# A change to a kernel

A Trainium2 kernel in Tile. Each change is traced through the code before it is run; then its result is given, and at the end why.

## The inputs

From the reference program:

~~~python
D_MODEL = 2048
BATCH = 1
SEQ = 256
DEPTH = 2
MIX_WIDTH = D_MODEL
GLA_HEADS = 8
GLA_DV = (MIX_WIDTH // 2) // GLA_HEADS
GLA_DK = GLA_DV // 2
GLA_GATE_RANK = 16
GLA_GATE_TAU = 16.0
GLA_CHUNK = 64
SB_HEADS = 8
SB_DH = (MIX_WIDTH // 2) // SB_HEADS
SB_BLOCK = 128
D_FF = 4 * D_MODEL
EPS = 1e-6
COL_SIZES = (
    GLA_HEADS * GLA_DK,
    GLA_HEADS * GLA_DK,
    GLA_HEADS * GLA_DV,
    GLA_HEADS * GLA_DV,
    GLA_GATE_RANK,
    SB_HEADS * SB_DH,
    SB_HEADS * SB_DH,
    SB_HEADS * SB_DH,
)
D_IN = sum(COL_SIZES)
COL_SPLITS = tuple(int(v) for v in np.cumsum(COL_SIZES)[:-1])
kernel_name = "hybrid_gla_stickbreaking_parallel_heads"
_drawn_inputs = setup_inputs
def setup_inputs(seed: int = 0) -> dict:
    key = jax.random.key(seed)
    ks = jax.random.split(key, 16)
    f32 = jnp.float32
    nrm = lambda k, shape, s: jax.random.normal(k, shape, f32) * s
    gain = lambda k, shape: 1.0 + 0.02 * jax.random.normal(k, shape, f32)
    return {
        "x": jax.random.normal(ks[0], (BATCH, SEQ, D_MODEL), f32),
        "attn_norm": gain(ks[1], (DEPTH, D_MODEL)),
        "w_in": nrm(ks[2], (DEPTH, D_MODEL, D_IN), D_MODEL ** -0.5),
        "w_gate_up": nrm(ks[3], (DEPTH, GLA_GATE_RANK, GLA_HEADS * GLA_DK), GLA_GATE_RANK ** -0.5),
        "b_gate": nrm(ks[4], (DEPTH, GLA_HEADS * GLA_DK), 0.1),
        "gla_out_norm": gain(ks[5], (DEPTH, GLA_DV)),
        "sb_q_norm": gain(ks[6], (DEPTH, SB_DH)),
        "sb_k_norm": gain(ks[7], (DEPTH, SB_DH)),
        "sb_out_norm": gain(ks[8], (DEPTH, SB_DH)),
        "w_o": nrm(ks[9], (DEPTH, MIX_WIDTH, D_MODEL), MIX_WIDTH ** -0.5),
        "mlp_norm": gain(ks[10], (DEPTH, D_MODEL)),
        "w_up": nrm(ks[11], (DEPTH, D_MODEL, D_FF), D_MODEL ** -0.5),
        "w_down": nrm(ks[12], (DEPTH, D_FF, D_MODEL), D_FF ** -0.5),
    }
def setup_inputs(seed=0):
    import zlib
    import numpy as np
    out = dict(_drawn_inputs(seed))
    spreads = {}
    factors = {'b_gate': 2.973,
     'gla_out_norm': 6.064,
     'sb_q_norm': 7.746,
     'sb_k_norm': 8.0,
     'sb_out_norm': 3.82}
    for name, (base, spread) in spreads.items():
        noise = np.random.default_rng([zlib.crc32(name.encode()), seed]).standard_normal(out[name].shape)
        drawn = base * np.exp(spread * noise) if base else spread * noise
        out[name] = __import__('jax').numpy.asarray(drawn.astype(out[name].dtype))
    for name, factor in factors.items():
        out[name] = (out[name] * factor).astype(out[name].dtype)
    return out
~~~

## The kernel

This version passes the check below. Parts that the changes do not touch are left out, as marked.

~~~python
import heapq
import math
from contextlib import ExitStack, nullcontext
import concourse.bass as bass
import concourse.tile as tile
from concourse import mybir
from concourse._compat import with_exitstack
from concourse.masks import make_identity
F32 = mybir.dt.float32
F32R = mybir.dt.float32r
BF16 = mybir.dt.bfloat16
AF = mybir.ActivationFunctionType
ALU = mybir.AluOpType
AX = mybir.AxisListType
P = 128
EPS = 1e-6
WARM0, WARM1 = 8, 6
DEPTH = 2
D = 2048
T = 256
NT = T // P
# ... lines 22 to 24 left out
DK = 64
DV = 128
CHUNK = 64
RANK = 16
GATE_TAU = 16.0
NEG = -1e30
C_GQ, C_GK, C_GV, C_GG = 0, 512, 1024, 2048
C_LR = 3072
C_SQ, C_SK, C_SV = 3088, 4112, 5136
class Plan:
    GAP = 0.06
    class Piece:
        def __init__(self, engine, length, fn, deps, lag):
            self.engine, self.length, self.fn, self.lag = engine, length, fn, lag
            self.deps = deps
            self.users = []
            for d in deps:
                d.users.append(self)
    def __init__(self):
        self.pieces = []
    def add(self, engine, length, fn, *deps, lag=0.0):
        flat = []
        for d in deps:
            flat.extend(d if isinstance(d, (list, tuple)) else [d])
        self.pieces.append(Plan.Piece(engine, length, fn, [d for d in flat if d], lag))
        return self.pieces[-1]
    def run(self):
        t = 0.0
        for p in self.pieces:
            if p.engine == "PE":
                p.due = t
                t += p.length
# ... lines 57 to 64 stand in the diff
        order, events, count = [], [], 0
        for p in self.pieces:
            if not p.deps:
                events.append((0.0, count, p))
                count += 1
        came = set()
        while events:
            now, _, p = heapq.heappop(events)
            if p is not None:
                if p.engine in ready:
                    heapq.heappush(ready[p.engine], (p.due, count, p))
                else:
                    came.add(p)
                count += 1
            for e in free:
                if free[e] > now + 1e-9:
                    continue
                if e in ready:
                    if not ready[e]:
                        continue
                    p = heapq.heappop(ready[e])[2]
                elif line[e] and line[e][0] in came:
                    p = line[e].pop(0)
# ... lines 88 to 124 left out
):
# ... lines 126 to 131 left out
    cpool = ctx.enter_context(tc.tile_pool(name="const", bufs=1, side="right"))
    xpool = ctx.enter_context(tc.tile_pool(name="resid", bufs=1, side="right"))
    apool = ctx.enter_context(tc.tile_pool(name="acts", bufs=19))
    ppool = ctx.enter_context(tc.tile_pool(name="parts", bufs=4))
    wpool = ctx.enter_context(tc.tile_pool(name="weights", bufs=3, side="right"))
# ... lines 137 to 140 left out
    def open_scope(space, **want):
        if space in scopes:
            scopes.pop(space).close()
        es = scopes[space] = ExitStack()
        for key, bufs in want.items():
            pools[key] = es.enter_context(
                tc.tile_pool(name=nm(key), bufs=bufs, reuse_waits="tile")
# ... lines 148 to 151 left out
    bpool = ctx.enter_context(
        tc.tile_pool(name="banks", bufs=1, space=PSUM, reuse_waits="tile")
    )
    turn_of = {"ps": 0, "acc": 0}
    def bank_tile(b, name):
        return bpool.tile([P, 512], F32, tag=f"b{b}", name=nm(name))
    def ps_tile():
        turn_of["ps"] += 1
        return bank_tile(4 + (turn_of["ps"] - 1) % 4, "ps")
    def acc_tile():
# ... lines 162 to 170 stand in the diff
    def bank(m):
        return bank_tile((1, 6, 5, 7, 2, 4, 3, 8).index(m), f"m{m}_")
    open_scope("sbuf", att=1)
    def stat(n):
        return spool.tile([P, n], F32, tag=f"st{n}", name=nm("st"))
    def f32(ap):
        return ap.bitcast(F32)
    nc.scalar.preload_act_table_set("natural_log_exp_and_others")
# ... lines 179 to 200 stand in the diff
            out=tri_f, in_=tri_f, compare_op=ALU.is_ge, fill=0.0,
            base=0, pattern=[[-1, P]], channel_multiplier=1,
        )
# ... lines 204 to 222 stand in the diff
    gcol = [cpool.tile([P, NA], F32, name="gcol_a"), cpool.tile([P, NB], F32, name="gcol_b")]
    cols = {}
    def load_gains(b, srcs):
        r = 0
        graw[b] = tmp("t2", [P, P], bufs=4)[: (NA, NB)[b]]
        for key, src, n in srcs:
            nc.sync.dma_start(
                graw[b][r : r + DEPTH * n, :], src.rearrange("l (k p) -> (l k) p", p=P)
# ... lines 231 to 233 left out
    def turn_gains(b):
        n = (NA, NB)[b]
        pg = ps_tile()
        nc.tensor.transpose(pg[:, :n], graw[b], ident[:n, :n])
        return nc.vector.tensor_copy(gcol[b], pg[:, :n]).ins
    def gain(key, l, k=0):
# ... lines 240 to 247 stand in the diff
    def load_small():
        load_gains(1, (
            ("sq", sb_q_norm, 1), ("sk", sb_k_norm, 1), ("mlp", mlp_norm, KT),
# ... lines 251 to 253 left out
    def finish_small():
        turn_gains(1)
        rq, rk = cols["sq"][1], cols["sk"][1]
        nc.vector.scalar_tensor_tensor(
            gqk, gcol[1][:, rq : rq + DEPTH], 1.0 / math.sqrt(DV),
            gcol[1][:, rk : rk + DEPTH], ALU.mult, ALU.mult,
        )
    xb = [xpool.tile([P, NT, 512], F32, name=f"xb{n}") for n in range(4)]
    xv = x.rearrange("b (t p) d -> p (b t) d", p=P)
    ov = out.rearrange("b (t p) d -> p (b t) d", p=P)
    def load_x(n, parts=1):
        w = 512 // parts
        for i in range(parts):
# ... lines 267 to 269 left out
    held = []
# ... lines 271 to 283 left out
    def inv_rms_parts(ss, n, width):
        v, y, t, t2, rr = stat(n), stat(n), stat(n), stat(n), stat(n)
        def mean():
            nc.vector.tensor_scalar(v, ss, 1.0 / width, EPS, ALU.mult, ALU.add)
        def root():
            nc.scalar.activation(y, v, AF.Ln)
            nc.scalar.activation(y, y, AF.Exp, scale=-0.5)
        def step():
            nc.vector.tensor_tensor(t, y, y, ALU.mult)
            nc.vector.scalar_tensor_tensor(t2, t, -0.5, v, ALU.mult, ALU.mult)
            nc.vector.scalar_tensor_tensor(rr, t2, 1.5, y, ALU.add, ALU.mult)
        return rr, (mean, root, step)
    def inv_rms(ss, n, width):
        rr, parts = inv_rms_parts(ss, n, width)
        for part in parts:
            part()
        return rr
    class Operand:
# ... lines 302 to 306 left out
            return self.t[i]
        def parts(self, k):
            t = self.t[k // 2]
# ... lines 310 to 317 stand in the diff
        def sums():
            a11, a21, a12, a22 = (t[:, k, r * P : (r + 1) * P] for k in range(2) for r in range(2))
            e.append(tmp("e", [P, 3, P], bufs=2))
            nc.vector.tensor_tensor(e[0][:, 2, :], a21, a11, ALU.subtract)
            nc.vector.tensor_tensor(a21, a21, a22, ALU.subtract)
            nc.vector.tensor_tensor(e[0][:, 0, :], a11, a21, ALU.subtract)
# ... lines 324 to 330 stand in the diff
                nc.scalar.activation(d[:, :, 0, :], src, AF.Copy)
        def low():
            for d, src in todo:
                nc.vector.tensor_tensor(d[:, :, 1, :], src, f32(d[:, :, 0, :]), ALU.subtract)
        return sums, high, low
    def operand_parts(op, n, h2, key, l, place):
        i = 2 * n + h2
        got = []
        def turn():
            pt = place()
            for j in range(2):
                for tt in range(NT):
                    c = (2 * h2 + j) * P
                    nc.tensor.transpose(
                        pt[:, j * T + tt * P : j * T + (tt + 1) * P],
                        xb[n][:, tt, c : c + P], ident,
                    )
            got.extend((pt[:, j * T : (j + 1) * T], gain(key, l, 2 * i + j)) for j in range(2))
        def high():
            d = op.pair(i)
            for j, (src, g) in enumerate(got):
                his.append(
                    nc.scalar.activation(d[:, j, 0, :], src, AF.Copy, scale=g).ins
                )
        def low():
# ... lines 356 to 366 left out
    def norm_operand(op, n, key, l, sums=False):
        for h2 in range(2):
            turn, high, low, scaled = operand_parts(op, n, h2, key, l, ps_tile)
# ... lines 370 to 377 left out
        for tt in range(NT):
# ... lines 379 to 390 left out
        for _ in range(n):
            nc.tensor.transpose(pw[:, :P], ident, ident)
    def row_of(col):
        pb = ps_tile()
        for tt in range(NT):
# ... lines 396 to 398 left out
        row = tmp("row", [P, T], bufs=2)
        nc.vector.tensor_copy(row, pb[:, :T])
        return row
    def weight_parts(w2d, r0, c0, kt, width, fine=False, halves=1, order=lambda k: None):
        full = 2048 // kt
        raw = wpool.tile([P, kt, full], F32, tag="raw", name=nm("raw"))
        src = w2d[r0 : r0 + kt * P, c0 : c0 + width].rearrange("(k p) n -> p k n", p=P)
# ... lines 406 to 408 left out
        for s in range(2):
            hk = kt // 2
            hi = ppool.tile([P, hk, full], F32R, tag="whi", name=nm("whi"), bufs=4)
            lo = ppool.tile([P, hk, full], F32R, tag="wlo", name=nm("wlo"), bufs=4)
# ... lines 413 to 420 left out
                    newest["lo"] = nc.vector.tensor_tensor(
                        lo[:, q : q + step, :width], r, f32(h), ALU.subtract
                    ).ins
            yield hi, lo
    def unit(op, w2d, row0, c0, width, groups=(0, 1, 2, 3), hooks={}, fine=0, split=False, order=lambda i, k: None):
        acc = acc_tile()
        ng = len(groups)
        def mm(g, s, j, whi, wlo, tt):
            k = 4 * g + 2 * s + j
            first = g == groups[0] and s == 0 and j == 0
            last = g == groups[-1] and s == 1 and j == 1
# ... lines 432 to 445 left out
        for i, g in enumerate(groups):
            parts = ahead or prep(i)
            if (fine and not ahead) or (split and i == ng - 1):
                parts = list(parts)
# ... lines 450 to 465 left out
    def unit_t(op, w2d, c0):
        acc = acc_tile()
        for g in range(2):
            for s, (whi, wlo) in enumerate(weight_parts(w2d, 8 * g * P, c0, 8, 256)):
                for j in range(4):
                    k = 8 * g + 4 * s + j
                    xh, _ = op.parts(k)
# ... lines 473 to 504 left out
    def sb_qk(acc, c, nh, h0, rst, scale, dst, wait):
# ... lines 506 to 508 left out
        def part(tt):
            nc.scalar.activation(
                nat[:, tt, :w], acc[tt][:, c : c + w], AF.Copy, scale=rst[:, tt : tt + 1]
            )
            head_sums(ss[:, tt * nh : (tt + 1) * nh], nat[:, tt, :w], nh)
# ... lines 514 to 522 left out
        def turn(h):
            pt = ps_tile()
            for j in range(2):
                for tt in range(NT):
                    nc.tensor.transpose(
                        pt[:, j * T + tt * P : j * T + (tt + 1) * P],
                        nat[:, tt, (h + j) * P : (h + j + 1) * P], ident,
# ... lines 530 to 532 left out
            if scale is None:
                nc.vector.tensor_copy(d, s)
            else:
                nc.vector.tensor_scalar(d, s, scale, None, ALU.mult)
        for i, h in enumerate(range(0, nh, 2)):
            after(wait + i, lambda h=h: turn(h))
    def sb_scores(qT, kT, h):
        zA, zB = ps_tile(), ps_tile()
        for j in range(2):
            nc.tensor.matmul(
                zA[:, j * T : (j + 1) * T], kT[:, h + j, 0:P], qT[:, h + j, :],
                start=(j == 0), stop=False, skip_group_check=True,
            )
            nc.tensor.matmul(
                zB[:, j * P : (j + 1) * P], kT[:, h + j, P:T], qT[:, h + j, P:T],
                start=(j == 0), stop=False, skip_group_check=True,
            )
# ... lines 550 to 556 stand in the diff
        a = tmp("ha", [P, W], bufs=1)
        nc.scalar.activation(a[:, : 2 * T], za, AF.Abs)
        nc.scalar.activation(a[:, 2 * T :], zb, AF.Abs)
        nc.scalar.activation(a, a, AF.Exp, scale=-1.0)
# ... lines 561 to 563 left out
        sph = tmp("hh", [P, W], F32R, bufs=1)
        spl = tmp("hl", [P, W], F32R, bufs=1)
        nc.scalar.activation(sph, a, AF.Copy)
        nc.vector.tensor_tensor(spl, a, f32(sph), ALU.subtract)
        return za, zb, sph, spl
    def sb_weights(za, zb, sph, spl):
        for part in (spl, sph):
            p0, p1 = part[:, : 2 * T], part[:, 2 * T :]
# ... lines 572 to 575 left out
            ):
                nc.tensor.matmul(
                    o, lhs, rhs, start=False, stop=(part is sph), skip_group_check=True
                )
        A = tmp("hA", [P, 3 * T], bufs=1)
# ... lines 581 to 596 left out
    def norm_pair(po, o=None):
# ... lines 598 to 616 left out
        for tt in range(NT):
# ... lines 618 to 626 left out
    load_x(0, parts=2)
# ... lines 628 to 631 left out
    for l in range(DEPTH):
# ... lines 633 to 635 left out
        if l == 0:
# ... lines 637 to 648 left out
            after(2, build_constants)
# ... lines 650 to 652 left out
                hT, wl, 0, C_SV, 512, hooks=hooks, fine=1,
                order=lambda i, k: his[4 * i + (3 if i else k)] if i or k else None,
            )
            v = tmp("v4", [P, NT, 512], bufs=2)
# ... lines 657 to 663 stand in the diff
                hooks={(0, s): lambda n=2 + s: norm_operand(hT, n, "attn", l) for s in range(2)},
            )
            v = tmp("v4", [P, NT, 512], bufs=2)
            values(uv, v)
        def sb_heads(g, qT, kT, v, first):
            state = {}
            def scores(hp):
                state[hp] = sb_scores(qT, kT, 2 * hp)
                after(3, lambda: weights(hp))
            def weights(hp):
                state[hp] = sb_weights(*state[hp])
                after(1, lambda: outs(hp))
            def outs(hp):
                po = ps_tile()
                for j in range(2):
                    sb_out(po, j, state[hp], v, 2 * hp + j)
                o = norm_pair(po)
                after(3, lambda: to_operand(mixed, 4 + 2 * g + hp, o, gain("so", l)))
            for hp in range(2):
                after(first[hp], lambda hp=hp: scores(hp))
# ... lines 684 to 688 left out
        lr = tmp("lr", [P, NT, RANK], bufs=1)
        for tt in range(NT):
            nc.vector.tensor_scalar(
                lr[:, tt, :], ua[tt][:, :RANK], rst[:, tt : tt + 1], None, ALU.mult
            )
        qT = act_tile(F32)
        sb_qk(ua, RANK, 2, 0, rst, gqk[:, l : l + 1], qT, 5)
        gt = {}
        def gate_rows():
            lrT = tmp("lrT", [RANK + 1, T], bufs=1)
            nc.gpsimd.memset(lrT, 1.0)
            plr = ps_tile()
            for tt in range(NT):
                nc.tensor.transpose(plr[:RANK, tt * P : (tt + 1) * P], lr[:, tt, :], ident)
            nc.vector.tensor_copy(lrT[:RANK, :], plr[:RANK, :T])
            gt["row"] = row_of(rst)
            gt["lrT"] = lrT
        def gates(b):
            if b == 0:
                gt["e"] = [act_tile(F32) for _ in range(3)]
                gt["dec"] = tmp("dec", [P, 4, 4], bufs=1)
            eb, enb, ekd = gt["e"]
            pl = ps_tile()
# ... lines 712 to 718 stand in the diff
            nc.scalar.activation(a, pl, AF.Abs)
            nc.scalar.activation(a, a, AF.Exp, scale=-1.0)
            nc.scalar.activation(a, a, AF.Ln, bias=1.0)
            nc.vector.scalar_tensor_tensor(a, pl, 0.0, a, ALU.min, ALU.subtract)
            bc = tmp("t2", [P, 512], bufs=4)
# ... lines 724 to 730 stand in the diff
                return t[:, bs, :].rearrange("p e t -> p (e t)")
            nc.scalar.activation(fl(eb), bc, AF.Exp, scale=1.0 / GATE_TAU)
            nc.scalar.activation(fl(enb), bc, AF.Exp, scale=-1.0 / GATE_TAU)
            bc3 = bc.rearrange("p (n c) -> p n c", c=CHUNK)
            nc.vector.tensor_tensor(
                a.rearrange("p (n c) -> p n c", c=CHUNK),
                bc3[:, :, CHUNK - 1 : CHUNK].to_broadcast([P, 8, CHUNK]), bc3, ALU.subtract,
            )
            nc.scalar.activation(fl(ekd), a, AF.Exp, scale=1.0 / GATE_TAU)
            nc.gpsimd.tensor_copy(
                gt["dec"][:, bs, :],
                eb[:, bs, :].rearrange("p e (n c) -> p e n c", c=CHUNK)[:, :, :, CHUNK - 1],
            )
            rb = gt["row"].unsqueeze(1).to_broadcast([P, 2, T])
            for t in (eb, enb, ekd):
                nc.gpsimd.tensor_tensor(t[:, bs, :], t[:, bs, :], rb, ALU.mult)
# ... lines 747 to 762 left out
        dec = gt["dec"]
        qz = []
        for b in range(2):
# ... lines 766 to 769 left out
            for half in range(2):
                ps = slice(half * DK, (half + 1) * DK)
                nc.vector.scalar_tensor_tensor(
                    z[ps, :, half, :], t[ps], DK ** -0.5,
                    eb[ps, 2 * b : 2 * b + 2, :], ALU.mult, ALU.mult,
                )
            qz.append(z)
        ke, kd = act_tile(F32), act_tile(F32)
        for b in range(2):
            t = join(unit_t(hT, wl, C_GK + b * 256))
            bs = slice(2 * b, 2 * b + 2)
            nc.vector.tensor_tensor(ke[:, bs, :], t, enb[:, bs, :], ALU.mult)
            nc.vector.tensor_tensor(kd[:, bs, :], t, ekd[:, bs, :], ALU.mult)
        def turn_k(tt):
            pk = ps_tile()
            for e in range(4):
                nc.tensor.transpose(
                    pk[:, e * P : (e + 1) * P], kd[:, e, tt * P : (tt + 1) * P], ident
                )
            for half in range(2 - tt):
                ps = slice(half * CHUNK, (half + 1) * CHUNK)
                nc.vector.tensor_copy(kdz["t"][ps, 2 * tt + half, :], pk[ps, :])
        for tt in range(NT):
            after(1 + tt, lambda tt=tt: turn_k(tt))
        ons = {}
        def gla_pair(e, v, vc):
# ... lines 796 to 816 stand in the diff
                ps = slice(half * CHUNK, (half + 1) * CHUNK)
                sl = slice(n * CHUNK, (n + 1) * CHUNK)
                nc.tensor.matmul(
                    psc[ps, tt * P : (tt + 1) * P], ke[:, e, sl],
                    qz[e // 2][:, e % 2, :, sl],
                    start=(tt == 0), stop=True, skip_group_check=True,
                )
            sc = tmp("t2", [P, 512], bufs=4)
            sc3 = sc.rearrange("p (b c) -> p b c", c=P)
            for half in range(2):
                ps = slice(half * CHUNK, (half + 1) * CHUNK)
                off = slice((1 - half) * CHUNK, (2 - half) * CHUNK)
                nc.gpsimd.memset(sc3[ps, :, off], 0.0)
# ... lines 830 to 860 stand in the diff
        for g in range(2):
            v = values(unit(hT, wl, 0, C_GV + g * 512, 512), tmp("v4", [P, NT, 512], bufs=2))
            for hp in range(2):
                after(1 + 3 * hp, lambda e=2 * g + hp, v=v, c=hp * 2 * P: gla_pair(e, v, c))
        ug = unit(hT, wl, 0, C_GG, 512)
        assert not held
        open_scope("sbuf", mlp=1)
        hm = Operand()
        ssq = new_ssq()
        ssq2 = new_ssq()
# ... lines 871 to 876 stand in the diff
        def vector(dst, a, b, *deps, op=ALU.add):
            return add("DVE", V1, lambda: combine(dst(), a(), b(), op), *deps)
        units = [("g", 0, 0), ("o", 0, 0), ("o", 0, 1)]
        units += [(k, q, n2) for q in range(4) for k in ("up", "down") for n2 in range(2)]
        def pair_order(u):
            if units[u][0] != "o":
                return range(8), {j for j in range(8) if fast(j)}
            if units[u][2] == 0:
                return (4, 5, 6, 7, 0, 1, 2, 3), {0, 1}
# ... lines 886 to 898 stand in the diff
            tot = stat(NT)
            rr, (mean, root, step) = inv_rms_parts(tot, NT, D)
            def total():
                nc.vector.tensor_reduce(tot, ss, AX.X, ALU.add)
                mean()
            a = add("DVE", 0.3, total, sq)
            b = add("ACT", 0.6, root, a)
            return rr, add("DVE", 0.4, step, b)
        def made(f, got, tag_fast, first):
            box = []
            def part(k):
                if not box:
                    box.extend(f())
                box[k]()
            e = first
            if tag_fast:
                e = add("DVE", 1.25, lambda: part(0), first)
            b = add("ACT", A1 * (2 if tag_fast else 1), lambda: part(1), e)
            return add("DVE", 1.1 if tag_fast else V1, lambda: part(2), b)
        def turned(n, h2, m, op, key, ll, sums=False):
            turn, high, low, scaled = operand_parts(op, n, h2, key, ll, lambda: bank(m))
            i = 2 * n + h2
            a = add("PE", 4 * TR, turn, x_done[n], free[m])
# ... lines 922 to 930 left out
        def weights(u, i):
            kind, q, n2 = units[u]
            if kind == "g":
                src = wl[4 * i * P : (4 * i + 4) * P, C_GG + 512 : C_GG + 1024]
            elif kind == "o":
                src = w_o[l][2 * i * P : (2 * i + 2) * P, n2 * 1024 : (n2 + 1) * 1024]
            elif kind == "up":
                c0 = q * 2048 + n2 * 1024
                src = w_up[l][2 * i * P : (2 * i + 2) * P, c0 : c0 + 1024]
            else:
                r0 = q * 2048 + 2 * i * P
                src = w_down[l][r0 : r0 + 2 * P, n2 * 1024 : (n2 + 1) * 1024]
            return src.rearrange("(k p) n -> p k n", p=P)
        def load(u, i):
            box = []
            x = len(raws)
            def fn():
                if x % 4 == 0:
                    box.append(tmp("raw2", [P, 2, 1024], bufs=1))
                else:
                    box.append(wpool.tile([P, 2, 1024], F32, tag="raw", name=nm("raw")))
                dst = box[0]
                if units[u][0] == "g":
                    dst = dst.rearrange("p k (c n) -> p (k c) n", c=2)
                nc.sync.dma_start(dst, weights(u, i))
            readers = []
# ... lines 957 to 983 stand in the diff
        def steps(u, j, is_fast, r, ld, readers):
            kind, q, _ = units[u]
            op = {"g": hT_now, "o": mixed, "up": hm, "down": up.get(q)}[kind]
            def blk(k, tt, j=j):
                sl = slice(tt * P, (tt + 1) * P)
                return lambda: (op.t[j][:, k, 0, sl], op.t[j][:, k, 1, sl])
            if kind == "g":
                for s in range(2):
                    yield parts(
                        lambda s=s: r()[:, s, :].rearrange("p (c n) -> p c n", c=2),
                        readers, ld,
                    ), [(m, [(blk(k, tt, 2 * j + s), k) for k in range(2)])
                        for tt, m in enumerate((1, 6))]
# ... lines 997 to 1002 stand in the diff
                        lambda c=c: r()[:, :, c * 512 : (c + 1) * 512], readers, ld
                    ), [(m, [(blk(k, tt), k) for k in range(2)]) for tt, m in enumerate(ms)]
                return
            box = {}
            def row(k):
# ... lines 1008 to 1010 left out
            def first():
                box["13"] = tmp("ts", [P, 2, 512], bufs=1)
                ends = r().rearrange("p k (c n) -> p (k c) n", c=2)[:, ::3, :]
                combine(box["13"], ends, b12().unsqueeze(1).to_broadcast([P, 2, 512]))
            def fourth():
                box["4"] = tmp("t4", [P, 512], bufs=1)
                combine(box["4"], b12(), r()[:, 1, :512])
            t13 = add("DVE", V2, first, ld, sums13[-1] if sums13 else [])
            t2 = vector(b12, lambda: box["13"][:, 0, :], lambda: r()[:, 1, 512:], t13)
            t4 = add("DVE", V1, fourth, t2, sums4[-1] if sums4 else [])
            readers.extend((t13, t2, t4))
            sums13.append([])
            sums4.append([])
            yield parts(lambda: row(1), readers, ld), [
                (2, [(blk(1, 0), 0)]), (3, [(ext(1), 1)]),
# ... lines 1026 to 1035 left out
        def product(m, blocks, box, begin, end):
            if begin:
                banks[m] = bank(m)
            for i, (a, c) in enumerate(blocks):
                ah, al = a()
                h, lo = box["h"][:, c], box["l"][:, c]
# ... lines 1042 to 1047 left out
        def down_tail(u):
            kind, q, n2 = units[u]
            end = kind == "down" and q == 3 and l + 1 == DEPTH
# ... lines 1051 to 1076 left out
            def half(c, p):
# ... lines 1078 to 1086 left out
        def up_tail(u):
# ... lines 1088 to 1104 left out
            def half(h, p):
                box["r", h] = []
                for tt, m in enumerate(((2, 4), (3, 8))[h]):
# ... lines 1108 to 1110 left out
                    def relu(tt=tt):
                        nc.scalar.activation(
                            box[h][:, tt, :], box[h][:, tt, :], AF.Relu,
                            scale=rr[:, tt : tt + 1],
                        )
                    box["r", h].append(add("ACT", A1, relu, a, rr_done))
            def turn(h):
                _, q, n2 = units[u]
# ... lines 1119 to 1148 left out
        def gate(g):
# ... lines 1150 to 1169 left out
            for hp in range(2):
# ... lines 1171 to 1190 left out
                def high(e=e, box=box):
# ... lines 1192 to 1194 left out
                def low(e=e, box=box):
# ... lines 1196 to 1204 left out
        def turn_gated():
            g, cost, turn, a, m, e, high, low, scaled, box = turns.pop(0)
# ... lines 1207 to 1211 left out
            else:
                b = add("ACT", A1, high, p)
                done["o", 0, e] = add("DVE", 0.7, low, b)
                free[m] = [b, done["o", 0, e]]
        def gate_copies(g, src, ready):
            def copy(tt):
                if tt == 0:
                    gates_t[g] = act_tile(F32, (P, NT, 512))
                nc.scalar.activation(
                    gates_t[g][:, tt, :], src(tt), AF.Copy, scale=rst[:, tt : tt + 1]
                )
            for tt in range(NT):
                gate_done[g, tt] = add(
                    "ACT", A1, lambda tt=tt: copy(tt), ready(tt), gate_done.get((g, 0))
                )
            gate(g)
        def g_tail(p):
            gate_copies(1, lambda tt: banks[(1, 6)[tt]], lambda tt: p[(1, 6)[tt]])
            for tt, m in enumerate((1, 6)):
                free[m] = [gate_done[1, tt]]
        for m in (5, 7, 1, 6, 2, 4, 3, 8):
            free[m] = []
# ... lines 1234 to 1240 stand in the diff
                tails[u] = (up_tail if kind == "up" else down_tail)(u)
            begun, p, k = set(), {}, 0
            lasts = [j for j in order if j in quick][-1]
            for j in range(4) if kind == "g" else order:
                final = j == (3 if kind == "g" else order[-1])
                r, ld, readers = load(u, j)
                for (box, h, lo), prods in steps(u, j, j in quick, r, ld, readers):
                    ready = done.get((kind, q, j))
                    for m, blocks in prods:
# ... lines 1250 to 1265 stand in the diff
                        turn_gated()
                    if k < 2 and was and was[0] == "up":
                        tails[u - 1][2](k)
                    if k < 2 and was == ("o", 0, 0) or was == ("o", 0, 1) and k < 2:
                        n = 2 * was[2] + k
                        for h2 in range(2):
                            done["up", 0, 2 * n + h2] = turned(
                                n, h2, ((5, 7), (1, 6))[k][h2], hm, "mlp", l, sums=True
                            )
# ... lines 1275 to 1282 stand in the diff
            if kind == "g":
                g_tail(p)
            if kind == "o" and n2 == 1:
                rr, rr_done = norm_end([squares(n, ssq) for n in range(4)], ssq)
        if l + 1 < DEPTH:
            st["rst"], _ = norm_end([squares(n, ssq2) for n in range(4)], ssq2)
        with tc.manual_schedule(engines=MANUAL):
# ... lines 1290 to 1295 left out
def build(shapes):
# ... lines 1297 to 1301 left out
    for name in _INS:
        shape, dtype = shapes[name]
        args.append(
            nc.dram_tensor(
# ... lines 1306 to 1308 left out
    for i, (shape, dtype) in enumerate(_OUTS):
        dt = _mybir.dt.from_np(_np.dtype(dtype))
        args.append(nc.dram_tensor(f"out_{i}_dram", shape, dt, kind="ExternalOutput").ap())
# ... lines 1312 to 1321 left out
~~~

## The check

Each version is built for the chip and then run in the instruction-level simulator with its race detector on. The run must end, and the outputs must be finite and agree with the reference within bounds. A version can fail by a data race, a semaphore race, a deadlock, NaN or inf, wrong values, a read of memory that it has not written, or a refusal by the build. The simulator fills memory that was never written with NaN and refuses most reads of bytes that still belong to an earlier tile. Tile gives a tile its slot at its first write; tiles of one tag take their slots in the order in which the code first writes them, while other ready work may be reordered; a deadlock over slots is found when the kernel is built. The race detector takes semaphore waits and drains, with what follows from them, as order. Queue order serves between TensorE's matmuls and transposes, except in the row-tile case below; on another engine it does not order a compute instruction's write after an earlier compute instruction's read, whatever the distance. It also counts as data races, when nothing orders them, two engines on one PSUM bank and 32-partition quadrant, reads included; two matmuls from different row tiles of one tiling mode into one bank and quadrant; and two Pool instructions in which different Q7 cores both read or both write the same 16 partitions, the cores being counted from each operand's start partition. A wait on an engine's compute instruction covers its earlier compute instructions. Most reads of SBUF or PSUM bytes last written under another tensor's name are refused, padding included.

## Change 1, to the kernel above

~~~diff
--- before.py
+++ after.py
@@ -57,8 +57,8 @@
         for p in reversed(self.pieces):
             if p.engine != "PE":
                 p.due = min([u.due for u in p.users], default=t) - p.length - p.lag - self.GAP
-        line = {e: [p for p in self.pieces if p.engine == e] for e in ("PE", "SP")}
-        free = dict.fromkeys(("PE", "SP", "DVE", "ACT"), 0.0)
+        line = {e: [p for p in self.pieces if p.engine == e] for e in ("PE", "SP", "POOL")}
+        free = dict.fromkeys(("PE", "SP", "POOL", "DVE", "ACT"), 0.0)
         left = {p: len(p.deps) for p in self.pieces}
         at = dict.fromkeys(self.pieces, 0.0)
         ready = {"DVE": [], "ACT": []}
@@ -162,9 +162,12 @@
         turn_of["acc"] += 1
         b = 2 * ((turn_of["acc"] - 1) % 2)
         return [bank_tile(b, "acc"), bank_tile(b + 1, "acc")]
-    ATT = ("v4", "lr", "lrT", "ha", "hh", "hl", "hA", "on", "dec", "S", "kdz", "row", "bc")
+    ATT = ("wg", "reset", "gmask", "mask16", "v4", "lr", "lrT", "ha", "hh", "hl", "hA", "on", "dec", "S", "kdz", "row", "bc")
     MLP = ("whi5", "wlo5", "sxh", "sx", "ts", "t4", "raw2")
-    MANUAL = {mybir.EngineType.PE, mybir.EngineType.DVE, mybir.EngineType.Activation}
+    MANUAL = {
+        mybir.EngineType.PE, mybir.EngineType.DVE, mybir.EngineType.Activation,
+        mybir.EngineType.Pool,
+    }
     def tmp(tag, shape, dt=F32, bufs=2):
         pool = pools["att"] if tag in ATT else pools["mlp"] if tag in MLP else tpool
         return pool.tile(list(shape), dt, tag=tag, name=nm(tag), bufs=bufs)
@@ -179,22 +182,35 @@
     ident = cpool.tile([P, P], F32, name="ident")
     make_identity(nc, ident)
     ident16 = cpool.tile([P, P], BF16, name="ident16")
-    mask16 = cpool.tile([P, P], BF16, name="mask16")
     tri = cpool.tile([P, P], F32R, name="tri")
     nones = cpool.tile([P, P], F32R, name="nones")
-    gmask = cpool.tile([P, CHUNK], F32, name="gmask")
-    reset = cpool.tile([P, T], F32, name="reset")
     kdz = {}
-    def new_kdz():
-        kdz["t"] = tmp("kdz", [P, 3, 512], bufs=1)
-        nc.gpsimd.memset(kdz["t"], 0.0)
-    def build_constants():
-        nc.vector.tensor_copy(ident16, ident)
+    lc = {}
+    def layer_constants():
+        mask16 = lc["mask16"] = tmp("mask16", [P, P], BF16, bufs=1)
         nc.gpsimd.memset(mask16, 0.0)
         nc.gpsimd.affine_select(
             out=mask16, in_=mask16, compare_op=ALU.is_gt, fill=NEG,
             base=0, pattern=[[1, P]], channel_multiplier=-1,
         )
+        gmask = lc["gmask"] = tmp("gmask", [P, CHUNK], bufs=1)
+        nc.gpsimd.memset(gmask, 1.0)
+        for half in range(2):
+            nc.gpsimd.affine_select(
+                out=gmask[half * CHUNK : (half + 1) * CHUNK, :],
+                in_=gmask[half * CHUNK : (half + 1) * CHUNK, :],
+                compare_op=ALU.is_ge, fill=0.0,
+                base=0, pattern=[[1, CHUNK]], channel_multiplier=-1,
+            )
+        reset = lc["reset"] = tmp("reset", [P, T], bufs=1)
+        nc.gpsimd.memset(reset, 1.0)
+        nc.gpsimd.memset(
+            reset.rearrange("p (n c) -> p n c", c=CHUNK)[:, :, 0:1], 0.0
+        )
+        kdz["t"] = tmp("kdz", [P, 3, 512], bufs=1)
+        nc.gpsimd.memset(kdz["t"], 0.0)
+    def build_constants():
+        nc.vector.tensor_copy(ident16, ident)
         tri_f, nones_f = tmp("t2", [P, P], bufs=4), tmp("t2", [P, P], bufs=4)
         nc.gpsimd.memset(tri_f, -1.0)
         nc.gpsimd.affine_select(
@@ -204,19 +220,7 @@
         nc.vector.tensor_copy(tri, tri_f)
         nc.gpsimd.memset(nones_f, -1.0)
         nc.vector.tensor_copy(nones, nones_f)
-        nc.gpsimd.memset(gmask, 1.0)
-        for half in range(2):
-            nc.gpsimd.affine_select(
-                out=gmask[half * CHUNK : (half + 1) * CHUNK, :],
-                in_=gmask[half * CHUNK : (half + 1) * CHUNK, :],
-                compare_op=ALU.is_ge, fill=0.0,
-                base=0, pattern=[[1, CHUNK]], channel_multiplier=-1,
-            )
-        nc.gpsimd.memset(reset, 1.0)
-        nc.gpsimd.memset(
-            reset.rearrange("p (n c) -> p n c", c=CHUNK)[:, :, 0:1], 0.0
-        )
-        new_kdz()
+        layer_constants()
     NA = KT * DEPTH
     NB = NA + 4 * DEPTH
     graw = {}
@@ -240,8 +244,8 @@
         b, r0, n = cols[key]
         c = r0 + l * n + k
         return gcol[b][:, c : c + 1]
-    wg = cpool.tile([RANK + 1, 512], F32, name="wg")
     def load_gate_up(l):
+        wg = lc["wg"] = tmp("wg", [RANK + 1, 512], bufs=1)
         nc.sync.dma_start(wg[0:RANK], w_gate_up[l])
         nc.sync.dma_start(wg[RANK : RANK + 1], b_gate[l : l + 1, :])
     gqk = cpool.tile([P, DEPTH], F32, name="gqk")
@@ -310,8 +314,9 @@
             return t[:, k % 2, 0, :], t[:, k % 2, 1, :]
         def both(self, k):
             return self.t[k // 2][:, k % 2].rearrange("p a t -> p (a t)")
+    KINDS = "DFPFFDFP"
     def fast(i):
-        return i in (1, 3, 5)
+        return KINDS[i] == "F"
     def forms(op, i, t, tag):
         e = []
         todo = []
@@ -324,7 +329,7 @@
             nc.vector.tensor_tensor(e[0][:, 1, :], a12, e[0][:, 0, :], ALU.subtract)
         def high():
             if e:
-                op.x[i] = tmp(tag, [P, 3, 2, P], F32R, bufs=3)
+                op.x[i] = tmp(tag, [P, 3, 2, P], F32R, bufs=KINDS.count("F"))
                 todo.append((op.x[i], e[0]))
             todo.append((op.pair(i), t))
             for d, src in todo:
@@ -550,7 +555,7 @@
         for j in range(2):
             for o in (zA[:, j * T : j * T + P], zB[:, j * P : (j + 1) * P]):
                 nc.tensor.matmul(
-                    o, ident16, mask16, start=False, stop=(j == 1), skip_group_check=True
+                    o, ident16, lc["mask16"], start=False, stop=(j == 1), skip_group_check=True
                 )
         za, zb = zA, zB[:, :T]
         W = 3 * T
@@ -657,7 +662,7 @@
             after(3, lambda a=uv, b=v: values(a, b))
         else:
             open_scope("sbuf", att=1)
-            new_kdz()
+            layer_constants()
             load_gate_up(l)
             uv = unit(
                 hT, wl, 0, C_SV, 512,
@@ -712,7 +717,7 @@
             for e in range(2):
                 ee = 2 * b + e
                 nc.tensor.matmul(
-                    pl[:, e * T : (e + 1) * T], wg[:, ee * P : (ee + 1) * P], gt["lrT"],
+                    pl[:, e * T : (e + 1) * T], lc["wg"][:, ee * P : (ee + 1) * P], gt["lrT"],
                     start=(e == 0), stop=True, skip_group_check=True,
                 )
             a = tmp("t2", [P, 512], bufs=4)
@@ -724,7 +729,7 @@
             for e in range(2):
                 es = slice(e * T, (e + 1) * T)
                 nc.vector.tensor_tensor_scan(
-                    bc[:, es], reset, a[:, es], 0.0, ALU.mult, ALU.add
+                    bc[:, es], lc["reset"], a[:, es], 0.0, ALU.mult, ALU.add
                 )
             bs = slice(2 * b, 2 * b + 2)
             def fl(t):
@@ -796,21 +801,20 @@
             pu = ps_tile()
             S = tmp("S", [P, 3, P], bufs=3)
             for n in range(3):
-                u = pu[:, n * P : (n + 1) * P]
                 for half in range(2):
                     ps = slice(half * DK, (half + 1) * DK)
                     nc.tensor.matmul(
-                        u[ps, :], kdz["t"][:, n, e * P + half * DK : e * P + (half + 1) * DK],
+                        pu[ps, n * P : (n + 1) * P],
+                        kdz["t"][:, n, e * P + half * DK : e * P + (half + 1) * DK],
                         v[:, n // 2, vc + half * P : vc + (half + 1) * P],
                         start=(n == 0), stop=True, skip_group_check=True,
                     )
-                if n == 0:
-                    nc.vector.tensor_copy(S[:, 0, :], u)
-                else:
-                    nc.vector.scalar_tensor_tensor(
-                        S[:, n, :], S[:, n - 1, :], dec[:, e, n : n + 1], u,
-                        ALU.mult, ALU.add,
-                    )
+            nc.vector.tensor_copy(S[:, 0, :], pu[:, :P])
+            for n in range(1, 3):
+                nc.vector.scalar_tensor_tensor(
+                    S[:, n, :], S[:, n - 1, :], dec[:, e, n : n + 1],
+                    pu[:, n * P : (n + 1) * P], ALU.mult, ALU.add,
+                )
             psc = ps_tile()
             for n in range(4):
                 tt, half = divmod(n, 2)
@@ -830,31 +834,27 @@
                 nc.vector.tensor_tensor(
                     sc3[ps, :, ps],
                     psc[ps, : 4 * CHUNK].rearrange("p (b c) -> p b c", c=CHUNK),
-                    gmask[ps, :].unsqueeze(1).to_broadcast([CHUNK, 4, CHUNK]), ALU.mult,
+                    lc["gmask"][ps, :].unsqueeze(1).to_broadcast([CHUNK, 4, CHUNK]), ALU.mult,
                 )
             after(2, lambda: gla_out(e, v, vc, S, sc))
         def gla_out(e, v, vc, S, sc):
             po = ps_tile()
-            first = True
-            for j in range(2):
-                for tt in range(NT):
-                    o = po[:, (2 * j + tt) * P : (2 * j + tt + 1) * P]
-                    nc.tensor.matmul(
-                        o, sc[:, (2 * tt + j) * P : (2 * tt + j + 1) * P],
-                        v[:, tt, vc + j * P : vc + (j + 1) * P],
-                        start=first, stop=False, skip_group_check=True,
-                    )
-                    first = False
-                    for half in range(2):
-                        n = 2 * tt + half
-                        if n == 0:
-                            continue
-                        c0 = n * CHUNK
-                        ps = slice(half * CHUNK, (half + 1) * CHUNK)
-                        nc.tensor.matmul(
-                            o[ps, :], qz[e // 2][:, e % 2, j, c0 : c0 + CHUNK], S[:, n - 1, :],
-                            start=False, stop=(half == 1), skip_group_check=True,
-                        )
+            def block(j, tt):
+                return po[:, (2 * j + tt) * P : (2 * j + tt + 1) * P]
+            for i, (tt, j) in enumerate((tt, j) for tt in range(NT) for j in range(2)):
+                nc.tensor.matmul(
+                    block(j, tt), sc[:, (2 * tt + j) * P : (2 * tt + j + 1) * P],
+                    v[:, tt, vc + j * P : vc + (j + 1) * P],
+                    start=(i == 0), stop=False, skip_group_check=True,
+                )
+            for n, j in ((1, 0), (2, 0), (1, 1), (2, 1), (3, 0), (3, 1)):
+                tt, half = divmod(n, 2)
+                ps = slice(half * CHUNK, (half + 1) * CHUNK)
+                nc.tensor.matmul(
+                    block(j, tt)[ps, :],
+                    qz[e // 2][:, e % 2, j, n * CHUNK : (n + 1) * CHUNK], S[:, n - 1, :],
+                    start=False, stop=(half == 1), skip_group_check=True,
+                )
             if e % 2 == 0:
                 ons["t", e // 2] = act_tile(F32, (P, 2, 512))
             ons[e] = norm_pair(po, ons["t", e // 2][:, e % 2, :])
@@ -871,6 +871,7 @@
         plan = Plan()
         add = plan.add
         MM, TR, V2, V1, A2, A1 = 0.227, 0.108, 1.15, 0.61, 1.0, 0.55
+        ADD, ADD_LAG = 1.3, 4.5
         RING, RAWS = 5, 4
         def combine(dst, a, b, op=ALU.add):
             nc.vector.tensor_tensor(dst, a, b, op)
@@ -886,13 +887,12 @@
             return (4, 5, 6, 0, 7, 1, 2, 3), {0, 1}
         banks = {}
         free = {}
-        whi, wlo, raws = [], [], []
+        used, raws = [], []
         up, done = {}, {}
         x_done = {}
         for _ in range(RING):
             p = add("PE", 12 * MM, None)
-            whi.append([p])
-            wlo.append([p])
+            used.append([p])
         def squares(n, ss):
             return add("ACT", 2 * A1, lambda: norm_squares(n, ss), x_done[n])
         def norm_end(sq, ss):
@@ -957,27 +957,33 @@
             piece = add("SP", 2.9, fn, raws[x - RAWS] if x >= RAWS else [], lag=4.6)
             raws.append(readers)
             return (lambda: box[0]), piece, readers
-        def parts(src, readers, deps, n=2):
+        def parts(src, readers, deps, n=2, again=None):
             box = {}
-            i = len(whi)
+            i = len(used)
             def part(tag):
                 if i % RING == 0:
                     return tmp(tag + "5", [P, 2, 512], F32R, bufs=1)
                 return ppool.tile([P, 2, 512], F32R, tag=tag, name=nm(tag), bufs=RING - 1)
             def high():
-                box["h"] = part("whi")
+                box["h"], box["l"] = part("whi"), part("wlo")
                 nc.scalar.activation(box["h"][:, :n], src(), AF.Copy)
             def low():
-                box["l"] = part("wlo")
                 nc.vector.tensor_tensor(
                     box["l"][:, :n], src(), f32(box["h"][:, :n]), ALU.subtract
                 )
-            h = add("ACT", A2 if n == 2 else A1, high, deps, whi[i - RING], last.get("h"))
-            lo = add("DVE", V2 if n == 2 else V1, low, h, wlo[i - RING], last.get("l"))
-            last.update(h=h, l=lo)
-            whi.append([lo])
-            wlo.append([])
-            readers.extend((h, lo))
+            def negated():
+                nc.scalar.activation(box["l"], f32(box["h"]), AF.Copy, scale=-1.0)
+            def added():
+                nc.gpsimd.dma_start(box["l"], again, accum_op=ALU.add)
+            h = add("ACT", A2 if n == 2 else A1, high, deps, used[i - RING], last.get("h"))
+            last["h"] = h
+            readers.append(h)
+            if again is None:
+                lo = add("DVE", V2 if n == 2 else V1, low, h)
+                readers.append(lo)
+            else:
+                lo = add("POOL", ADD, added, add("ACT", A2, negated, h), lag=ADD_LAG)
+            used.append([lo])
             return box, h, lo
         last = {}
         sums13, sums4 = [], []
@@ -997,6 +1003,20 @@
                 return
             def ext(i):
                 return lambda: (op.x[j][:, i, 0, :], op.x[j][:, i, 1, :])
+            if kind != "o" and KINDS[j] == "D":
+                src = weights(u, j)
+                for k in range(2):
+                    made_of = parts(
+                        lambda k=k: r()[:, k, :].rearrange("p (c n) -> p c n", c=2),
+                        readers, ld, again=src[:, k, :].rearrange("p (c n) -> p c n", c=2),
+                    )
+                    if k == 0:
+                        made_of[0]["more"] = True
+                    yield made_of, [
+                        (m, [(blk(k, tt), c)])
+                        for c, ms in enumerate(((2, 4), (3, 8))) for tt, m in enumerate(ms)
+                    ]
+                return
             if not is_fast:
                 for c, ms in ((0, (2, 4)), (1, (3, 8))):
                     yield parts(
@@ -1234,7 +1254,7 @@
         hT_now, hT = hT, Operand()
         rr = rr_done = None
         gates_t, gate_done, turns, tails = {}, {}, [], {}
-        gate_copies(0, lambda tt: ug[tt], lambda tt: whi[RING - 1][0])
+        gate_copies(0, lambda tt: ug[tt], lambda tt: used[RING - 1][0])
         for u, (kind, q, n2) in enumerate(units):
             order, quick = pair_order(u)
             if kind != "g":
@@ -1250,16 +1270,17 @@
                         begin = m not in begun
                         if kind == "g":
                             end = final and k == 7
+                        elif m in (2, 4, 3, 8):
+                            end = final and "more" not in box
                         else:
-                            end = final if m in (2, 4, 3, 8) else j == lasts
+                            end = j == lasts
                         begun.add(m)
                         p[m] = add(
                             "PE", 3 * MM * len(blocks),
                             lambda a=(m, blocks, box, begin, end): product(*a),
                             h, lo, ready, free[m] if begin else [],
                         )
-                    whi[-1].append(p[m])
-                    wlo[-1].append(p[m])
+                        used[-1].append(p[m])
                     was = units[u - 1] if u else None
                     if kind == "g" and k == 4 or kind == "o" and n2 == 0 and k == 5:
                         turn_gated()
@@ -1275,8 +1296,10 @@
                     if u + 1 == len(units) and k < 2 and l + 1 < DEPTH:
                         for h2 in range(2):
                             turned(k, h2, ((5, 7), (1, 6))[k][h2], hT, "attn", l + 1)
-                    if final and kind != "g":
-                        tails[u][1](k % 2, p)
+                    if final and kind != "g" and "more" not in box:
+                        for c, m in enumerate((2, 3)):
+                            if m in [x for x, _ in prods]:
+                                tails[u][1](c, p)
                     k += 1
                 if j == lasts and kind != "g":
                     tails[u][0](p)
~~~

### Trace

1. The hunks, in diff order.
- `Plan.run`: a third in-order line and a `free` entry for "POOL".
- `ATT` gains `wg`, `reset`, `gmask`, `mask16`; `MANUAL` gains Pool.
- Four `cpool` tiles become `tmp` tiles in the att pool, made by `layer_constants` and `load_gate_up` and reached through `lc`.
- `KINDS = "DFPFFDFP"`: `fast` moves from {1,3,5} to {1,3,4,6}; `op.x` goes from 3 to 4 buffers.
- `gla_pair` and `gla_out`: VectorE's reads moved after all six matmuls in bank `pu`; matmuls reordered in bank `po`.
- `parts`: one `used` list replaces `whi`/`wlo`; an `again` path negates the high part on ScalarE and adds the weight by an accumulating Pool DMA.
- `steps`: a D branch. Unit loop: new `end`, `used` and tail conditions.

2. Layer constants. Who writes the bytes before the first read? At `l == 0`, `open_scope("sbuf", att=1)` has already run, and `after(2, build_constants)` ends with `layer_constants()`. At `l == 1`, `open_scope` precedes `layer_constants()` and `load_gate_up(l)`. Each call rebinds `lc[...]`, and `sb_scores`, `gates` and `gla_pair` fetch `lc[...]` when they run. No printed reader keeps an old name, and layer 1 does not read a layer 0 tile. The layer 0 `load_gate_up` call is on a left-out line, but `wg` only needs the att pool, opened near the top. The second memset of `reset` overlaps the first, and Tile tracks that write-after-write.

3. `gla_pair`. For n = 0, halves 0 and 1 write partitions 0-63 and 64-127 with `start=True`, each clearing its own two quadrants of the bank. For n = 1 and 2 the bits of columns 128-383 are clear, so those matmuls overwrite. All six contract over 128 partitions, so there is one row tile. DVE then reads `pu[:, :P]`, and steps n = 1, 2 read `S[:, n-1]`. Moving the reads after all six matmuls takes VectorE out of the bank between TensorE's writes. The arithmetic is unchanged.

4. `gla_out`. The i = 0 matmul, (tt 0, j 0), clears the whole bank on all quadrants. i = 1..3 go to blocks 2, 1 and 3, whose bits are clear, and overwrite. Next come n = 1, 2, 1, 2, 3, 3: n = 1 adds to tt 0 partitions 64-127, n = 2 to tt 1 partitions 0-63, n = 3 to tt 1 partitions 64-127. Each finds its bits set, as the Trainium skill's PSUM page describes accumulation without `first_mm`. Every block is written before it is added to. Sums agree.

5. Values on the D path. `high` gives h = round(w); `negated` writes l = -h over all of `[P, 2, 512]`; `added` does l += w from DRAM. The result is w - h, what `low` computed. Source: `src[:, k, :]` is [128, 1024], split to [128, 2, 512], the same columns as `r()[:, k, :]`. Block c = 0 goes to banks 2 and 4, c = 1 to 3 and 8, with operand row k: over k = 0, 1 this covers the four pairs that the P branch covers.

6. Legality of the DMA. It is issued from GpSimd, into SBUF. The Trainium skill's DMA page ties accumulate, and a cast to float32r, to that queue, so float32 into an F32R tile belongs there. Whether the two combine in one DMA the skill does not say; no printed line refuses it. The destination names each element once.

7. Ordering of the DMA. The same page warns that an accumulate reads its destination and writes later. The earlier writer of `box["l"]` is `negated` on ScalarE; Tile gives the DMA a semaphore wait on it. Products read `box["l"]` and wait for the DMA's completion. No other access falls between. `again` reads a weight that nothing writes, so raw-slot reuse cannot disturb it, and `readers` rightly holds only `h` there.

8. Does dropping `last["l"]` break the `wlo` slots? First writes may now swap: `low` of piece i on DVE against `negated` of piece i+1 on ACT. `high` of i still waits for `used[i - RING]`, which holds the earlier `lo` and every product, since the append moved inside the loop over `m`. When i is the oldest unfinished piece, `high` of i+5 cannot start, so live pieces lie in i..i+4. One of these five is `i % 5 == 0` and uses `wlo5`; four use the pool with `bufs=RING - 1` = 4. A swap never makes a fifth live tile, and slots come from those free at first write. A rigid rotation of slots would be a risk, which no printed line shows.

9. The POOL line. Pieces enter it in plan order, each depending on one `negated`. `negated` depends on `h`, which depends on products five pieces back. Products on PE run in plan order too. All edges point to earlier pieces, so no cycle forms.

10. The unit loop. For up/down the order is 0..7: D at 0 and 5, F at 1, 3, 4, 6, P at 2 and 7. `lasts` = 6; for "o" it stays 1. Final j is 7 (P), or 3 for "o", where the D branch is barred by `kind != "o"`. The final yields are (2, 4), then (3, 8), so the tail calls are c = 0, then c = 1, and `end` is true once per bank. At k = 0, D now also begins 3 and 8; these wait for `free[3]` and `free[8]`, set by the previous unit's c = 1 tail, which comes earlier in the plan. Turns at k < 2 use banks 5, 7, 1, 6, first taken by F at j = 1, as before.

11. Operand forms. Pairs 4 and 6 now need `op.x`; `fast` drives both the maker and `pair_order`. `done["up", 0, 4..7]` is made at k < 2, before j = 4. `bufs=KINDS.count("F")` = 4 equals the live count per operand.

12. Space. The const pool loses 256 + 256 + 1024 + 2048 = 3584 bytes per partition. The mlp scope gains 3072 bytes for each of the tags `sxh` and `sx`, so 2560 net. The total cannot be formed from the printed lines; the move of constants offsets most of the growth.

13. Weighing. No certain fault appears. The riskiest new access is the accumulating DMA into `box["l"]`, closed by its dependence on `negated` and by the products' dependence on `lo`; the residual doubts are swapped `wlo` first writes and a builder refusal. The forecast is that the check passes.

Verdict before the run: it passes the check (chance of passing: 68 in 100).

### Result

The version passed the check.

## Why change 1 passed

A near version deadlocked:

~~~text
DeadlockException: Deadlock detected!
Tile raw2_788_3976 (needed by I-3977, InstDMACopy from kernel.py::954) is waiting for a slot of tag 'raw2' of pool 'mlp_516' (bufs=1); all of that tag's slots are held by raw2_721_3674.
Tile raw_794_3996 (needed by I-3997, InstDMACopy from kernel.py::954) is waiting for a slot of tag 'raw' of pool 'weights' (bufs=3); all of that tag's slots are held by raw_745_3785, raw_768_3869, raw_774_3909.
Tile sxh_781_3944 (needed by I-3946, InstActivation from kernel.py::335) is waiting for a slot of tag 'sxh' of pool 'mlp_516' (bufs=3); all of that tag's slots are held by sxh_676_3459, sxh_681_3479, sxh_754_3823.
[cut]
~~~

From that version to this one (the hunks that bear on the fault; 10 others are left out):

~~~diff
--- before.py
+++ after.py
@@ -329,5 +330,5 @@
         def high():
             if e:
-                op.x[i] = tmp(tag, [P, 3, 2, P], F32R, bufs=3)
+                op.x[i] = tmp(tag, [P, 3, 2, P], F32R, bufs=KINDS.count("F"))
                 todo.append((op.x[i], e[0]))
             todo.append((op.pair(i), t))
~~~

The easiest place to break was the slot count for the fast operand forms. `KINDS = "DFPFFDFP"` with `return KINDS[i] == "F"` makes pairs 1, 3, 4 and 6 fast; the old kernel had three, `i in (1, 3, 5)`. `high` gives each fast pair its own tile, `op.x[i] = tmp(tag, [P, 3, 2, P], F32R, ...)`, and `ext` reads `op.x[j]` in every unit that uses that operand. All four must therefore be live together, and `bufs=KINDS.count("F")` is 4.

The near version kept `bufs=3`. Its message has `sxh_781_3944` waiting for a slot of `sxh` "(bufs=3)", held by `sxh_676_3459`, `sxh_681_3479` and `sxh_754_3823`: three tiles held, a fourth asked for. Likely the holders are earlier fast pairs of the same operand, freed only after products queued behind the fourth. The waits on `raw` and `raw2` are likely the same stall backing up into the weight loads; the rest of the cycle is cut.

The slot rule comes from the code and the message. The constants moved into the att scope take 3584 bytes per partition out of `cpool`, likely to pay for the added 3072-byte slots; no run shows a space refusal. The old kernel's three fast pairs were protected by `bufs=3`.

On a chip. No chip run of this version is shown, and a pass in the simulator leaves that open.

The trace in hindsight. Step 11 decided it: "`bufs=KINDS.count("F")` = 4 equals the live count per operand" is the line the near run lacked. Step 13 ranked the accumulating DMA as the riskiest access, but the near version's fault was the `sxh` slots, and the one printed hunk that differs does not touch that DMA. The pass settles, for the simulator, the open doubts: an accumulating DMA from float32 into an F32R tile is accepted, the `wlo` slots do not deadlock, though no run shows whether their first writes did swap, and the space fits. Step 10 rested on the left-out tail bodies for `free[3]` and `free[8]`; step 11 on the left-out callers of `forms`; step 12 on `sx` taking the same count; step 2 on the left-out layer 0 call of `load_gate_up`.

To carry over. When a change raises how many pieces of an operand get their own tile of one tag, count the tiles that later readers keep live together and compare it with that tag's `bufs`.
